# Decoder layer with recurrent mixing, cross-attention, grouped expert routing and final norm

A Trainium2 kernel in Tile, and a series of changes to it. Each change is traced through the code, then its result is given.

The dense part streams weights by DMA from `SY`, splits each value into two `F32R` parts on `S` and `V`, and multiplies on `PE` into the four `pmm` and four `psm` banks. `to_rows` then transposes the sixteen blocks of `xT` into `hn`, and router logits give every token one group of four experts and two experts in it. The expert part walks four groups of 24 weight units through ten slots; for each group it gathers token rows with a one-hot matmul, runs gate, up and down matmuls, and scatters the weighted result back into `hn`. `SP` and `PE` keep code order, while the scheduler orders the other engines, gives each tile its slot at its first write and inserts the semaphore waits. `final_norm` scales `hn` by gains that wait in borrowed weight slots, and stores the output.

## The inputs

The reference program's inputs, by name, type and shape:

~~~text
x: float32 [1, 256, 2048]
mem: float32 [1, 256, 2048]
norm_mix: float32 [1, 2048]
w_in: float32 [1, 2048, 5120]
pool_w: float32 [1, 4, 256, 256]
pool_scale: float32 [1, 1024]
hgrn_lb_logits: float32 [2, 1024]
hgrn_norm: float32 [1, 128]
w_out: float32 [1, 2048, 2048]
norm_xattn: float32 [1, 2048]
norm_mem: float32 [1, 2048]
xattn_wq: float32 [1, 2048, 2048]
xattn_wk: float32 [1, 2048, 2048]
xattn_wv: float32 [1, 2048, 2048]
xattn_wo: float32 [1, 2048, 2048]
norm_ffn: float32 [1, 2048]
router_group: float32 [1, 2048, 4]
router_expert: float32 [1, 2048, 16]
w_gate: float32 [1, 16, 2048, 512]
w_up: float32 [1, 16, 2048, 512]
w_down: float32 [1, 16, 512, 2048]
norm_final: float32 [2048]
~~~

## The kernel

This version passes the check below. Parts that the changes do not touch are left out, as marked.

~~~python
import math
from contextlib import ExitStack
import concourse.bass as bass
import concourse.tile as tile
from concourse import mybir
from concourse._compat import with_exitstack
F32 = mybir.dt.float32
F32R = mybir.dt.float32r
I32 = mybir.dt.int32
I8 = mybir.dt.int8
AF = mybir.ActivationFunctionType
OP = mybir.AluOpType
AX = mybir.AxisListType
PSUM = bass.MemoryType.PSUM
D, T, KT, HEADS, DF, NE = 2048, 256, 16, 8, 512, 16
EPS = 1e-6
WINDOWS = (2, 4, 8, 16)
LEVELS = (2, 4, 8, 16, 32, 64, 128)
CAP = 64
WARM = 6
R1, R1B, R2, RAW = 5, 1, 2, 6
SLOTS = R1 + R1B + 1 + R2 + 1
TWO63 = float(2.0 ** 63)
TINY = float(2.0 ** -60)
LAST = (slice(0, 256), slice(256, 384), slice(384, 512))
C_ID, C_ONES, C_IOTA, C_TRI, C_LOW, C_SEL, C_LEV = 0, 128, 256, 320, 448, 464, 484
C_END = C_LEV + 64 * len(LEVELS)
V_MIX, V_XA, V_MEM, V_FFN, V_FIN, V_PS, V_LB0, V_LB1, V_HN, V_END = 0, 16, 32, 48, 64, 80, 88, 96, 104, 105
@with_exitstack
def tile_layer(ctx, tc, a, out, dbg=None):
    nc = tc.nc
    V, S, G, PE, SY = nc.vector, nc.scalar, nc.gpsimd, nc.tensor, nc.sync
    mm = PE.matmul
    def f(ap):
        return ap.bitcast(F32)
    consts = ctx.enter_context(tc.tile_pool(name="consts", bufs=1))
    stat = ctx.enter_context(tc.tile_pool(name="stat", bufs=1))
    raw = ctx.enter_context(tc.tile_pool(name="raw", bufs=4))
    raws = [0]
    dense = ctx.enter_context(ExitStack())
    wp = dense.enter_context(tc.tile_pool(name="wp", bufs=3))
    act2 = dense.enter_context(tc.tile_pool(name="act2", bufs=8))
    dst = dense.enter_context(tc.tile_pool(name="dst", bufs=1))
    half1 = dense.enter_context(ExitStack())
    act1 = half1.enter_context(tc.tile_pool(name="act1", bufs=8))
    attv = dense.enter_context(ExitStack())
    kvv = attv.enter_context(tc.tile_pool(name="kvv", bufs=4))
    wx = attv.enter_context(tc.tile_pool(name="wx", bufs=2))
    kvk = attv.enter_context(tc.tile_pool(name="kvk", bufs=4))
    actB = attv.enter_context(tc.tile_pool(name="actB", bufs=KT))
    pmm = dense.enter_context(tc.tile_pool(name="pmm", bufs=4, space=PSUM))
    psm = dense.enter_context(tc.tile_pool(name="psm", bufs=4, space=PSUM))
    ctx.enter_context(tc.manual_schedule(engines={mybir.EngineType.SP, mybir.EngineType.PE}))
    now, due = [0], []
    def at(d, fn):
        due.append((now[0] + d, len(due), fn))
    def step():
        now[0] += 1
        while True:
            ready = sorted((x for x in due if x[0] <= now[0]), key=lambda x: x[:2])
            if not ready:
                return
            i = due.index(ready[0])
            due[i] = (math.inf,) + due[i][1:]
            ready[0][2]()
    def flush():
        while any(x[0] < math.inf for x in due):
            step()
    pieces, state = [], {"dma": 0, "split": 0}
    rawt, hil = {}, {}
    def add_pieces(ap, order=None):
        i = len(pieces)
        for n in order or range(ap.shape[0]):
            pieces.append(ap[n])
        return i
    def raw_tile():
        n = raws[0] % RAW
        raws[0] += 1
        if n < 4:
            return raw.tile([128, 1024], F32, name="raw")
        return raw.tile([128, 1024], F32, name="rx", bufs=2)
    def load_raw(ap):
        t = raw_tile()
        SY.dma_start(t, ap)
        return t
    def load(n):
        while state["dma"] <= min(n, len(pieces) - 1):
            i = state["dma"]
            rawt[i] = load_raw(pieces[i])
            state["dma"] += 1
    def split_ap(pool, src):
        hi = pool.tile([128, 1024], F32R, name="wh")
        lo = pool.tile([128, 1024], F32R, name="wl")
        S.activation(hi, src, AF.Copy)
        state["ins"] = V.tensor_tensor(lo, src, f(hi), op=OP.subtract).ins
        return hi, lo
    AHEAD = 2
    def weights(i):
        while state["split"] <= min(i + AHEAD, len(pieces) - 1):
            s = state["split"]
            load(s + RAW - 2)
            hil[s] = split_ap(wp, rawt.pop(s))
            state["split"] += 1
        return hil.pop(i)
    def act_tile(pool):
        return pool.tile([128, 2, T], F32R, name="act")
    def actA(kt):
        return act1 if kt < 8 else act2
    def act_scaled(dst, src, col):
        S.activation(dst[:, 0], src, AF.Copy, scale=col)
        V.scalar_tensor_tensor(dst[:, 1], src, col, f(dst[:, 0]), op0=OP.mult, op1=OP.subtract)
    def act_plain(dst, src):
        S.activation(dst[:, 0], src, AF.Copy)
        V.tensor_tensor(dst[:, 1], src, f(dst[:, 0]), op=OP.subtract)
    def mm_tile(w=512):
        return pmm.tile([128, 512], F32, name="mm")[:, :w]
    def sm_tile(w=T):
        return psm.tile([128, 512], F32, name="sm")[:, :w]
    def half_t(ps, i, xs, h, first, last):
        step()
        hi, lo = weights(i)
        for k in range(8):
            sl = slice(128 * k, 128 * k + 128)
            x = xs[8 * h + k]
            mm(ps, hi[:, sl], x.rearrange("p a t -> p (a t)"), start=first and k == 0, stop=False)
        for k in range(8):
            mm(ps[:, :T], lo[:, 128 * k:128 * k + 128], xs[8 * h + k][:, 0], start=False, stop=last and k == 7)
    def joined(dst, ps):
        V.tensor_reduce(dst, ps.rearrange("p (a t) -> p t a", a=2), AX.X, OP.add)
    def proj_t(i0, xs):
        ps = mm_tile()
        for h in range(2):
            half_t(ps, i0 + h, xs, h, h == 0, h == 1)
        return ps
    def proj_n(i0, xs):
        ps = [mm_tile() for _ in range(2)]
        for h in range(8):
# ... lines 138 to 149 left out
    def inv_rms(dst, ps, n):
        S.activation(dst, ps, AF.Ln, bias=eps, scale=1.0 / n)
        S.activation(dst, dst, AF.Exp, scale=-0.5)
    def rms_bcast(dst, sq):
        ps = sm_tile()
        mm(ps, ones, sq, start=True, stop=True)
        inv_rms(dst, ps, D)
    def rms_cols(dst, *sqs):
        ps = sm_tile(2)
        for t in range(2):
            for i, sq in enumerate(sqs):
                mm(ps[:, t:t + 1], sq[:, 128 * t:128 * t + 128], ones[:, :1], start=i == 0,
                   stop=i == len(sqs) - 1)
        inv_rms(dst, ps, D)
    def add_sq(sq, src, kt):
        t = sq if kt == 0 else dst.tile([128, T], F32, name="sqt", bufs=2)
        G.tensor_tensor(t, src, src, op=OP.mult)
        if kt:
            G.tensor_tensor(sq, sq, t, op=OP.add)
    def out_order(n_first):
        o = [(j, 1) for j in range(n_first)] + [(j, 0) for j in range(n_first)]
        return o + [(j, h) for j in range(n_first, KT) for h in (0, 1)]
# ... lines 172 to 181 left out
    vec = consts.tile([128, V_END], F32, name="vec")
# ... lines 183 to 185 left out
    tok = firsts.enter_context(tc.tile_pool(name="tok", bufs=4))
    zero = firsts.enter_context(tc.tile_pool(name="zero", bufs=1)).tile([128, T], F32, name="zero")
# ... lines 188 to 191 left out
    def load_tokens(ap):
        t = tok.tile([128, 1024], F32, name="tok")
        SY.dma_start(t, ap)
        return t
# ... lines 196 to 201 left out
    lbv = consts.tile([128, 16], F32, name="lbv")
    SY.dma_start(lbv, a["vec"][:, V_LB0:V_LB0 + 16])
    cst = consts.tile([128, C_TRI], F32, name="cst")
# ... lines 205 to 207 left out
    eps = consts.tile([128, 1], F32, name="eps")
    V.memset(eps, EPS)
    def normed(pool, load_c, gain, sq):
        xs, held = [], {}
        def src(kt):
            c, k = divmod(kt, 4)
            if k == 0 and c not in held:
                held[c] = load_c(c)
            return held[c][:, 256 * k:256 * k + 256]
        def job(kt):
            x = act_tile(pool(kt))
            act_scaled(x, src(kt), vec[:, gain + kt:gain + kt + 1])
            xs.append(x)
        return (xs, [lambda kt=kt: job(kt) for kt in range(KT)],
                [lambda kt=kt: add_sq(sq, src(kt), kt) for kt in range(KT)])
    def stats(name):
        return (dst.tile([128, T], F32, name=name + "b"), dst.tile([128, 2], F32, name=name + "c"))
    sqm = dst.tile([128, T], F32, name="sqx")
    rmb, rmc = stats("rm")
    m1, jobs, squares = normed(lambda kt: actB, lambda c: mt[c], V_MEM, sqm)
    hil[0] = [wp.tile([128, 1024], F32R, name=n) for n in ("wh", "wl")]
# ... lines 229 to 238 left out
    mark = stat.tile([128, 1], F32, name="mark")
    first = f(hil[3][1])[:, :1]
    late = G.tensor_tensor(mark, first, first, op=OP.mult)
    def behind(j):
        with tc.issue_after(late.ins):
            j()
# ... lines 245 to 249 left out
    sqx = dst.tile([128, T], F32, name="sqx")
    r1b = dst.tile([128, T], F32, name="r1b")
    h1, xt = [], {}
    def square(kt):
        c, k = divmod(kt, 4)
        if k == 0:
            xt[c] = load_tokens(a["xP"][c])
        add_sq(sqx, xt[c][:, 256 * k:256 * k + 256], kt)
    def normal(kt):
        c, k = divmod(kt, 4)
        x = act_tile(actA(kt))
        n = dst.tile([128, T], F32, name="sqt", bufs=2)
        V.scalar_tensor_tensor(n, xt[c][:, 256 * k:256 * k + 256], vec[:, V_MIX + kt:V_MIX + kt + 1], r1b,
                               op0=OP.mult, op1=OP.mult)
        S.activation(x[:, 0], n, AF.Copy)
        V.tensor_tensor(x[:, 1], n, f(x[:, 0]), op=OP.subtract)
        h1.append(x)
# ... lines 267 to 270 left out
    for j in range(KT):
        if j % 4 == 0:
            kts[j // 4] = kvk.tile([128, 1024], F32, name="kk")
# ... lines 274 to 279 left out
    for b in range(4):
        v = kvv.tile([128, 1024], F32, name="vv")
# ... lines 282 to 286 left out
    lbt = consts.tile([128, 5, 8], F32, name="lbt")
# ... lines 288 to 302 left out
    hv = mixers.enter_context(tc.tile_pool(name="hv", bufs=1, side="right"))
    v_nat = hv.tile([128, 2, 1024], F32, name="v_nat")
    hg = mixers.enter_context(tc.tile_pool(name="hg", bufs=1))
    lev = hg.tile([128, len(LEVELS) * 64], I8, name="lev")
    lev_raw = raw_tile()[:, :len(LEVELS) * 64]
    SY.dma_start(lev_raw, a["cst"][:, C_LEV:])
    V.tensor_copy(lev, lev_raw)
    for b in range(2):
# ... lines 311 to 313 left out
    def sigmoid(dst, src):
        S.activation(dst, src, AF.Exp, scale=-1.0)
        V.tensor_scalar(dst, dst, TWO63, 1.0, op0=OP.min, op1=OP.add)
        S.activation(dst, dst, AF.Ln)
        S.activation(dst, dst, AF.Exp, scale=-1.0)
    def one(name, bufs):
        return hg.tile([128, T], F32, name=name, bufs=bufs)
    def hgrn_head(h):
        base = i_h + 6 * h
        kq = hg.tile([128, 2, T], F32, name="kq", bufs=2)
        ps = proj_t(base, h1)
        x = one("pre", 3)
        joined(x, ps)
        sg = one("sg", 2)
        sigmoid(sg, x)
        V.tensor_scalar(kq[:, 0], sg, noml[:, h:h + 1], oml[:, h:h + 1], op0=OP.mult, op1=OP.add)
        V.tensor_scalar(sg, sg, oml[:, h:h + 1], lb[:, h:h + 1], op0=OP.mult, op1=OP.add)
        S.activation(sg, sg, AF.Ln)
        ca = one("ca", 2)
        for t in range(2):
            ts = slice(128 * t, 128 * t + 128)
            V.tensor_tensor_scan(ca[:, ts], ones, sg[:, ts], 0.0, OP.mult, OP.add)
        ps = proj_t(base + 2, h1)
        x = one("pre", 3)
        joined(x, ps)
        sg = one("sg", 2)
        sigmoid(sg, x)
        V.tensor_tensor(kq[:, 1], sg, x, op=OP.mult)
        gate = one("gate", 2)
        hgrn_mix(h, kq, ca, gate)
        ps = proj_t(base + 4, h1)
        x = one("pre", 3)
        joined(x, ps)
        sg = one("sg", 2)
        sigmoid(sg, x)
        V.scalar_tensor_tensor(gate, sg, vec[:, V_HN:V_HN + 1], x, op0=OP.mult, op1=OP.mult)
    def hgrn_mix(h, kq, ca, gate):
        sc = hg.tile([128, 3, 128], F32, name="sc", bufs=2)
        diag = sc[:, 0:3:2]
        def two(ap):
            return ap.rearrange("p (t n) -> p t n", t=2)
        def self_score():
            ps = sm_tile()
            for t in range(2):
                ts = slice(128 * t, 128 * t + 128)
                mm(ps[:, ts], kq[:, 0, ts], kq[:, 1, ts], start=True, stop=True)
            V.tensor_tensor(diag, two(ps), ident[:, None, :].to_broadcast([128, 2, 128]), op=OP.mult)
        xls = {}
        def scaled(li):
# ... lines 363 to 371 left out
            B = LEVELS[li]
# ... lines 373 to 381 left out
        def late(ap, B):
            if len(ap.shape) == 3:
                return ap.rearrange("p t (n b) -> p t n b", b=B)[:, :, :, B // 2:]
            return ap.rearrange("p (n b) -> p n b", b=B)[:, :, B // 2:]
        def score4(li):
            four = sm_tile(512)
            pss = [(i, four[:, 128 * (i - li):128 * (i - li) + 128]) for i in range(li, li + 4)]
            for i, ps in pss:
                xl = xls.pop(i)
                if i == len(LEVELS):
                    mm(ps, xl[:, :128], xl[:, 128:], start=True, stop=True)
                    continue
                B = LEVELS[i]
# ... lines 395 to 407 left out
        def value():
            vs = slice(128 * h, 128 * h + 128)
            po = sm_tile()
            mm(po, v_nat[:, 0, vs], sc[:, 0:2].rearrange("p a b -> p (a b)"), start=True, stop=False)
            mm(po[:, 128:], v_nat[:, 1, vs], sc[:, 2], start=False, stop=True)
            sq = one("post", 3)
            S.activation(sq, po, AF.Square)
            hold.update(po=po, sq=sq)
# ... lines 416 to 436 left out
    def pool_load(b):
        bands[b] = split_ap(wx, load_raw(a["pool"][2 * b]))[0].rearrange("p (w t n) -> p w t n", w=2, t=2)
    def pool_load2(b):
        pws[b] = split_ap(wx, load_raw(a["pool"][2 * b + 1]))
    pls = {}
    def pool_mean(g):
        b, w = divmod(g, 2)
        cnt = one("gate", 2)
        SY.dma_start(cnt, a["icnt"][g])
        pls[g] = []
        for c in range(2):
            ps = sm_tile()
            cs = slice(128 * c, 128 * c + 128)
            for n in range(4):
                t, part = divmod(n, 2)
                mm(ps, us[b, t, w][:, part, cs], bands[b][:, w, t], start=n == 0, stop=n == 3)
            pf = one("pre", 3)
            V.tensor_tensor(pf, ps, cnt, op=OP.mult)
            ph = hg.tile([128, T], F32R, name="xl", bufs=6)
            pw = hg.tile([128, T], F32R, name="e", bufs=4)
            S.activation(ph, pf, AF.Copy)
            V.tensor_tensor(pw, pf, f(ph), op=OP.subtract)
            pls[g].append((ph, pw))
    def pool_map(g):
        b, w = divmod(g, 2)
        hi, lo = pws[b]
        for d in range(2):
# ... lines 464 to 475 left out
    def means(b):
        pool_mean(2 * b)
        pool_mean(2 * b + 1)
    def maps(b):
        pool_map(2 * b)
        pool_map(2 * b + 1)
# ... lines 482 to 496 left out
    at(4, lambda: maps(1))
    xT = None
    def added(j, ps):
        for o in (0, T):
            V.tensor_tensor(xT[:, j], xT[:, j], ps[:, o:o + T], op=OP.add)
    sq2 = dst.tile([128, T], F32, name="sqx")
    h2 = []
    op, finish = {}, []
    for n, (j, h) in enumerate(o_order):
# ... lines 506 to 509 left out
        if n == 4:
            assert not any(x[0] < math.inf for x in due)
            mixers.close()
            keep = ctx.enter_context(tc.tile_pool(name="keep", bufs=1, side="right"))
            xT = keep.tile([128, KT, T], F32, name="xT")
            for c in range(4):
                SY.dma_start(xT[:, 4 * c:4 * c + 4].rearrange("p k t -> p (k t)"), a["xP"][c])
        if not first:
            finish.append(j)
        while xT is not None and finish:
            jj = finish.pop(0)
            ps = op[jj]
            added(jj, ps)
            x = act_tile(actA(jj))
            act_scaled(x, xT[:, jj], vec[:, V_XA + jj:V_XA + jj + 1])
            h2.append(x)
            add_sq(sq2, xT[:, jj], jj)
    atts = attv.enter_context(ExitStack())
    att = atts.enter_context(tc.tile_pool(name="attn", bufs=1))
    r2c = dst.tile([128, 2], F32, name="r2c")
    def q_scale():
        rms_cols(r2c, sq2)
        V.tensor_scalar(r2c, r2c, 512.0 ** -0.5, None, op0=OP.mult)
    at(4, q_scale)
    sm = [att.tile([128, 4, T], F32, name=f"sm{t}") for t in range(2)]
    red = att.tile([128, 2, 4, 4], F32, name="red")
    ksp, vsp, pTs, qts = {}, {}, {}, {}
    def k_split(h):
        ksp[h] = split_ap(wx, kts[h])
    def v_split(h):
        vsp[h] = split_ap(wx, vts[h])
# ... lines 541 to 559 left out
    def turn(h):
        pT = psm.tile([128, 2, T], F32, name="sm")
        for t in range(2):
            for m in range(2):
                PE.transpose(pT[:, m, 128 * t:128 * t + 128], sm[t][:, h, 128 * m:128 * m + 128], ident)
        p = att.tile([128, 2, 2, T], F32R, name="pT", bufs=2)
        S.activation(p[:, 0], pT, AF.Copy)
        V.tensor_tensor(p[:, 1], pT, f(p[:, 0]), op=OP.subtract)
        pTs[h] = p
    o2 = []
    def values(h):
        p = pTs[h]
        hi, lo = vsp[h]
        for j in range(4):
# ... lines 574 to 580 left out
            act_plain(x, ps)
            o2.append(x)
    k_split(0)
    for h in range(4):
        qts[h] = []
        for j in range(4):
            ps = proj_t(i_q + 2 * (4 * h + j), h2)
            q = act_tile(actB)
            qf = dst.tile([128, T], F32, name="sqt", bufs=2)
            joined(qf, ps)
            act_plain(q, qf)
            qts[h].append(q)
        if h < 3:
            at(2, lambda h=h: scores(h))
            at(3, lambda h=h: k_split(h + 1) if h < 2 else v_split(0))
            if h < 2:
                at(4, lambda h=h: turn(h))
            else:
                at(4, lambda: k_split(3))
    values(0)
# ... lines 601 to 608 left out
    order = []
    for g in range(NE // 4):
        for q in range(4):
            order += [a[n][p, q] for p in (2 * g, 2 * g + 1) for n in ("w_gate", "w_up")]
        order += [a["w_down"][p, c] for p in (2 * g, 2 * g + 1) for c in range(4)]
    rings, parts, units, taken = {}, [0], [], [0]
    slots, kept = [0], []
    def slot():
        while slots[0] % SLOTS in kept:
            slots[0] += 1
        n = slots[0] % SLOTS
        slots[0] += 1
        if n == R1 + R1B:
            return [raw.tile([128, 1024], F32, name="raw") for _ in range(4)], None
        if n == SLOTS - 1:
            t = keep.tile([128, KT, T], F32, name="xT").rearrange("p k t -> p (k t)")
        else:
            r = "ring1" if n < R1 else "ring1b" if n < R1 + R1B else "ring2"
            t = rings[r].tile([128, 4096], F32, name="wpiece")
        return [t[:, 1024 * i:1024 * i + 1024] for i in range(4)], t
    def fetch(n, halves=False):
        while parts[0] < min(n, 2 * len(order)):
            i, h = divmod(parts[0], 2)
            parts[0] += 1
            if h == 0:
                units.append(slot())
            quarters, whole = units[i]
            if i == len(order) - 1:
                if h == 1:
                    for c in LAST:
                        SY.dma_start(whole[:, 8 * c.start:8 * c.stop], a["w_last"][:, 8 * c.start:8 * c.stop])
            elif whole is None:
                for j in (2 * h, 2 * h + 1):
                    SY.dma_start(quarters[j].rearrange("p (k n) -> p k n", n=512),
                                 order[i][:, h, 2 * (j % 2):2 * (j % 2) + 2])
            elif halves:
                SY.dma_start(whole[:, 2048 * h:2048 * h + 2048].rearrange("p (k n) -> p k n", n=512), order[i][:, h])
            elif h == 0:
                SY.dma_start(whole.rearrange("p (s k n) -> p s k n", s=2, n=512), order[i])
    def unit():
        i = taken[0]
# ... lines 650 to 656 left out
    sq3 = dst.tile([128, T], F32, name="sqx")
    def group_logits(g):
        for c in range(4):
            mm(pl4[32 * c:32 * c + 32], rtg[:, 4 * g + c], xT[:, 4 * g + c], start=g == 0, stop=g == 2)
    def fold_logits():
        S.activation(l4, pl4, AF.Copy)
        for t in range(2):
            mm(pl[:, t], l4[:, 128 * t:128 * t + 128], sel, start=t == 0, stop=False, skip_group_check=True)
    def logits(j):
        for t in range(2):
            mm(pl[:, t], xT[:, j, 128 * t:128 * t + 128], rtg[:, j, :20], start=False, stop=j == KT - 1,
               skip_group_check=True)
    def to_rows(j, pt=None):
        pt = sm_tile() if pt is None else pt
        for t in range(2):
            ts = slice(128 * t, 128 * t + 128)
            PE.transpose(pt[:, ts], xT[:, j, ts], ident)
        S.activation(hn[:, :, 128 * j:128 * j + 128], pt.rearrange("p (t n) -> p t n", t=2), AF.Copy)
    opened = None
    for n, (j, h) in enumerate(wo_order):
# ... lines 677 to 679 left out
        if opened is None and len(o2) == KT:
            attv.close()
            hnp = ctx.enter_context(tc.tile_pool(name="hnp", bufs=1, side="right"))
            hn = hnp.tile([128, 2, D], F32, name="hn")
            rt = ctx.enter_context(tc.tile_pool(name="route", bufs=1, side="right"))
            rings["ring1"] = ctx.enter_context(tc.tile_pool(name="ring1", bufs=R1, side="right", reuse_waits="tile"))
            dr = ctx.enter_context(tc.tile_pool(name="dr", bufs=1, space=bass.MemoryType.DRAM))
            xs = dr.tile([128, KT, T], F32, name="xs")
            opened = n
        if n == KT - 1:
            half1.close()
            rings["ring1b"] = ctx.enter_context(tc.tile_pool(name="ring1b", bufs=R1B, side="right", reuse_waits="tile"))
        if n == KT + 1:
            rtd = dense.enter_context(tc.tile_pool(name="rtd", bufs=1))
            rtr = rtd.tile([128, KT, 20], F32, name="rtr")
            SY.dma_start(rtr.rearrange("p k n -> p (k n)"), a["rt"])
            rtg = rtd.tile([128, KT, 32], F32, name="rtg")
            G.memset(rtg, 0.0)
            V.tensor_tensor(rtg[:, :, :20], rtr, vec[:, V_FFN:V_FFN + KT, None].to_broadcast([128, KT, 20]),
                            op=OP.mult)
            trior = dst.tile([128, 256], F32R, name="rmb")
            cst2 = rtd.tile([128, C_LEV - C_TRI], F32, name="cst2")
            SY.dma_start(cst2, a["cst"][:, C_TRI:C_LEV])
            low, sel = cst2[:, 128:144], cst2[:, 144:164]
            S.activation(trior[:, :128], ones, AF.Copy)
            S.activation(trior[:, 128:], cst2[:, :128], AF.Copy)
            l4 = dst.tile([128, T], F32, name="r1b")
            pl4 = sm_tile()
            pl = sm_tile(40).rearrange("p (t n) -> p t n", t=2)
        if h == 1:
            if j % 2 and j < KT - 1:
                at(2, lambda j=j: SY.dma_start(xs[:, j - 1:j + 1], xT[:, j - 1:j + 1]))
            if j < KT - 1:
                add_sq(sq3, xT[:, j], j)
                if j < 12:
                    if j % 4 == 3:
                        at(2, lambda j=j: group_logits(j // 4))
                    if j == 11:
                        at(3, fold_logits)
                else:
                    at(2, lambda j=j: logits(j))
            else:
                sql = dst.tile([128, T], F32, name="sqt", bufs=2)
                S.activation(sql, xT[:, j], AF.Square)
        if opened is not None:
            early = min(1 + 3 * (n - opened + 1) // 7, 2 * R1 if n <= KT else 2 * (R1 + R1B))
            fetch(early if n < 2 * KT - 3 else 2 * (R1 + R1B) + 2, halves=True)
    flush()
    for j in range(2):
        to_rows(j)
    logits(KT - 1)
    r3c = stat.tile([128, 2], F32, name="r3c")
    rms_cols(r3c, sq3, sql)
    for j in range(2, 8):
        to_rows(j)
    sets = rt.tile([128, 10, 4], F32, name="sets")
    V.tensor_copy(sets, pl.rearrange("p t (s e) -> p (t s) e", e=4))
    gt, eq = (rtd.tile([128, 10, 4, 4], F32, name=n) for n in ("gt", "eq"))
# ... lines 738 to 742 left out
    place = rt.tile([128, 2, 5, 4], F32, name="place")
    V.tensor_reduce(place.rearrange("p t s e -> p (t s) e"), gt, AX.X, OP.add)
    ohg = rt.tile([128, 2, 4], F32, name="ohg")
    V.tensor_scalar(ohg, place[:, :, 0], 0.0, None, op0=OP.is_equal)
    pe = place[:, :, 1:5]
    def each(ap):
        return ap[:, :, :, None].to_broadcast([128, 2, 4, 4])
    mask = rtd.tile([128, 2, 4, 4], F32R, name="mask")
# ... lines 751 to 755 left out
    mm(pk[:, 16:], ones_r, masks[:, :16], start=False, stop=True, skip_group_check=True)
    pos = rt.tile([128, 2, NE], F32, name="pos")
    placed = V.scalar_tensor_tensor(pos.rearrange("p t e -> p (t e)"), pk, 1.0, f(masks), op0=OP.add, op1=OP.mult)
    to_rows(8)
    pn = sm_tile(16)
    mm(pn, ones_r, masks[:, :16], start=True, stop=False)
    mm(pn, ones_r, masks[:, 16:], start=False, stop=True)
    for j in range(9, KT):
        to_rows(j)
    most, mosti = rt.tile([128, 1], F32, name="most"), rt.tile([128, 1], I32, name="mosti")
    with tc.issue_after(placed.ins):
# ... lines 767 to 769 left out
    def rows_split(q, i):
        t = raw.tile([128, 2, 2, 256], F32R, name="rx", bufs=2)
        o = 512 * q + 256 * i
        src = hn[:, :, o:o + 256]
        S.activation(t[:, 0], src, AF.Copy)
        V.tensor_tensor(t[:, 1], src, f(t[:, 0]), op=OP.subtract)
        return t
    with tc.high_priority(), tc.issue_after(masked.ins):
        splits = [rows_split(0, i) for i in range(2)]
    def weights_of():
        scratch, used = ew.tile([128, 512], F32, name="yl"), [0]
        def small(n):
            used[0] += n
            return scratch[:, used[0] - n:used[0]]
        val, top = small(40).rearrange("p (s e) -> p s e", e=4), small(10).rearrange("p (t s) -> p t s", t=2)
        tops = top.rearrange("p t s -> p (t s)")[:, :, None]
        V.tensor_reduce(tops, sets, AX.X, OP.max)
        sec, two = small(40).rearrange("p (s e) -> p s e", e=4), small(10).rearrange("p (t s) -> p t s", t=2)
        V.scalar_tensor_tensor(sec, place.rearrange("p t s e -> p (t s) e"), 1.0, sets, op0=OP.is_equal, op1=OP.mult)
        V.tensor_reduce(two.rearrange("p t s -> p (t s)")[:, :, None], sec, AX.X, OP.add)
        V.tensor_tensor(val, sets, tops.to_broadcast([128, 10, 4]), op=OP.subtract)
        V.tensor_tensor(two, two, top, op=OP.subtract)
        eg, c1, c2 = (small(8).rearrange("p (t g) -> p t g", t=2) for _ in range(3))
        pg = small(2)
        for t in range(2):
            r = r3c[:, t:t + 1]
            S.activation(eg[:, t], val[:, 5 * t], AF.Exp, scale=r, accum_out=pg[:, t:t + 1])
            S.activation(c2[:, t], two[:, t, 1:], AF.Exp, scale=r)
        V.tensor_scalar(c1, c2, 1.0, None, op0=OP.add)
        V.tensor_tensor(c1, c1, pg[:, :, None].to_broadcast([128, 2, 4]), op=OP.mult)
        V.reciprocal(c1, c1)
        V.tensor_tensor(c1, c1, ohg, op=OP.mult)
        V.tensor_tensor(c2, c2, c1, op=OP.mult)
        comb, more = rt.tile([128, 2, NE], F32, name="comb"), small(32).rearrange("p (t g e) -> p t g e", t=2, g=4)
        c4 = comb.rearrange("p t (g e) -> p t g e", e=4)
        V.scalar_tensor_tensor(c4, pe, 0.0, each(c1), op0=OP.is_equal, op1=OP.mult)
        V.scalar_tensor_tensor(more, pe, 1.0, each(c2), op0=OP.is_equal, op1=OP.mult)
        V.tensor_tensor(c4, c4, more, op=OP.add)
        return comb
    rings["ring2"] = ctx.enter_context(tc.tile_pool(name="ring2", bufs=R2, reuse_waits="tile"))
    ew = ctx.enter_context(tc.tile_pool(name="ew", bufs=1, reuse_waits="tile"))
    pms = ctx.enter_context(tc.tile_pool(name="pms", bufs=2, space=PSUM, reuse_waits="tile"))
    pdn = ctx.enter_context(tc.tile_pool(name="pdn", bufs=2, space=PSUM, reuse_waits="tile"))
    pgu = ctx.enter_context(tc.tile_pool(name="pgu", bufs=4, space=PSUM, reuse_waits="tile"))
    xe = ew.tile([128, 2, T], F32, name="sg", bufs=2)
    G.tensor_copy(xe, xT[:, KT - 2:])
    fetch(2 * (SLOTS - 1))
    SY.dma_start(xs[:, KT - 2:], xe)
    fetch(2 * SLOTS)
    HS = (slice(0, 64), slice(64, 128))
    ssq = rt.tile([128, 2, 6], F32, name="ssq")
    def square_sum(t, i, c):
        junk = ew.tile([128, DF], F32, name="sg", bufs=2)[:, :c.stop - c.start]
        S.activation(junk, hn[:, t, c], AF.Square, accum_out=ssq[:, t, i:i + 1])
    def gain_rows(c, quarters):
        d = quarters[2 + c % 2][:, :512].rearrange("p (k n) -> p k n", n=128)
        for k in range(4):
            S.activation(d[:, k], ident, AF.Copy, scale=vec[:, V_FIN + 4 * c + k:V_FIN + 4 * c + k + 1])
        ps = pdn.tile([128, 512], F32, name="dn")
        mm(ps, ones, d.rearrange("p k n -> p (k n)"), start=True, stop=True)
        g = quarters[c // 2][:, 512 * (c % 2):512 * (c % 2) + 512]
        S.activation(g, ps, AF.Copy)
        return g
    def gains(c):
        for t in range(2):
            G.tensor_tensor(fo[:, t, 512 * c:512 * c + 512], hn[:, t, 512 * c:512 * c + 512], gain[c], op=OP.mult)
    def final_norm(fo, gain, n, gained):
        tot, r = (rt.tile([128, 2], F32, name=x, bufs=2) for x in ("tot", "fin"))
        V.tensor_reduce(tot, ssq[:, :, :n], AX.X, OP.add)
        inv_rms(r, tot, D)
        for t, c, e in ((0, 0, S), (1, 2, V), (0, 1, S), (0, 2, V), (0, 3, V), (1, 0, S), (1, 3, V), (1, 1, V)):
            o, x, rc = fo[:, t, 512 * c:512 * c + 512], hn[:, t, 512 * c:512 * c + 512], r[:, t:t + 1]
            if c not in gained:
                V.scalar_tensor_tensor(o, x, rc, gain[c], op0=OP.mult, op1=OP.mult)
            elif e is S:
                S.activation(o, o, AF.Copy, scale=rc)
            else:
                V.tensor_scalar(o, o, rc, None, op0=OP.mult)
            (S if e is S else SY).dma_start(out[:, t, 512 * c:512 * c + 512], o)
    def onehot(g):
        oh = ew.tile([128, 2, 256], F32R, name="oh")
        for t in range(2):
            V.tensor_tensor(oh[:, t].rearrange("p (s n) -> p s n", s=4),
                            iota[:, None, :].to_broadcast([128, 4, 64]),
                            pos[:, t, 4 * g:4 * g + 4, None].to_broadcast([128, 4, 64]), op=OP.is_equal)
        return oh
    def gather(h, q, i, oh, ps):
        hl = splits.pop(0)
        ps = ps.rearrange("p (j n) -> p j n", j=2)
        for j in range(2):
            sl = slice(128 * j, 128 * j + 128)
            for n in range(4):
                t, part = divmod(n, 2)
                mm(ps[:, j], hl[:, part, t, sl], oh[:, t], start=n == 0, stop=n == 3)
        k = V_FFN + 4 * q + 2 * i
        V.tensor_tensor(h[:, 2 * i:2 * i + 2], ps, vec[:, k:k + 2, None].to_broadcast([128, 2, 256]), op=OP.mult)
        gathers[0] += 1
        if gathers[0] < 2 * NE - 1:
            splits.append(rows_split(*divmod((gathers[0] + 1) % 8, 2)))
    gathers = [0]
    def slots_of(g, b, oh):
        cw = pms.tile([128, 512], F32, name="ms")
        for s in range(2):
            for t in range(2):
                o = 128 * b + 64 * s
                mm(cw[HS[s], 0:2], f(oh[:, t, o:o + 64]), cr[:, t, 4 * g + 2 * b + s], start=t == 0, stop=t == 1)
        cwt = rt.tile([128, 3], F32, name="cwt", bufs=4)
        V.tensor_copy(cwt[:, 0:2], cw[:, 0:2])
        V.tensor_scalar(cwt[:, 2:3], cw[:, 1:2], -1.0, None, op0=OP.mult)
        pt = pms.tile([128, 4, 128], F32, name="ms")
        for t in range(2):
            PE.transpose(pt[:, t], f(oh[:, t, 128 * b:128 * b + 128]), ident)
        ocT = ew.tile([128, T], F32R, name="ocT", bufs=2)
        V.tensor_copy(ocT, pt[:, 0:2].rearrange("p a b -> p (a b)"))
        return cwt, ocT
    def hidden(pg, pu, cwt):
        sg = ew.tile([128, DF], F32, name="sg", bufs=2)
        S.activation(sg, pg, AF.Exp, scale=cwt[:, 2:3])
        V.tensor_scalar(sg, sg, TWO63, 1.0, op0=OP.min, op1=OP.add)
        S.activation(sg, sg, AF.Ln)
        S.activation(sg, sg, AF.Exp, scale=-1.0)
        V.scalar_tensor_tensor(sg, pg, cwt[:, 1:2], sg, op0=OP.mult, op1=OP.mult)
        V.scalar_tensor_tensor(sg, pu, cwt[:, 1:2], sg, op0=OP.mult, op1=OP.mult)
        return sg
    def new_h():
        return ew.tile([128, 4, 256], F32, name="hgT", bufs=2)
    def scatter(ocT, last, c, cols, yh, yl):
        w = cols.stop - cols.start
        n = 1 if w == 512 else 2
        o = 512 * c + cols.start
        for t0 in range(0, 2, n):
            ps = pms.tile([128, 512], F32, name="ms")[:, :n * w].rearrange("p (t n) -> p t n", t=n)
            for i in range(n):
                to = ocT[:, 128 * (t0 + i):128 * (t0 + i) + 128]
                mm(ps[:, i], to, yh, start=True, stop=False)
                mm(ps[:, i], to, yl, start=False, stop=True)
            x = hn[:, t0:t0 + n, o:o + w]
            V.tensor_tensor(x, x, ps, op=OP.add)
            if last:
                for t in range(t0, t0 + n):
                    square_sum(t, sums[c, cols.start], slice(o, o + w))
    sums = {k: i for i, k in enumerate([(0, 0), (1, 0), (2, 0)] + [(3, c.start) for c in LAST])}
    with tc.issue_after(placed.ins):
        oh = onehot(0)
    hs = {0: new_h()}
    for i in range(2):
        gather(hs[0], 0, i, oh, pms.tile([128, 512], F32, name="ms"))
    comb = weights_of()
    cr = rt.tile([128, 2, NE, 2], F32, name="cr")
    V.tensor_copy(cr[:, :, :, 0], comb)
    V.tensor_copy(cr[:, :, :, 1], r3c[:, :, None].to_broadcast([128, 2, NE]))
    before, gain = [], None
    for g in range(NE // 4):
        acc = [[pgu.tile([128, 512], F32, name="gu") for _ in range(2)] for _ in range(2)]
        sgs = [None, None]
        for q in range(4):
            h = hs.pop(q)
            more = [] if q == 3 or q + 1 in hs else [0, 1]
            if more:
                hs[q + 1] = new_h()
            for b in range(2):
                for ps in acc[b]:
# ... lines 932 to 937 left out
                    if before:
                        scatter(*before.pop())
                    if more:
                        gather(hs[q + 1], q + 1, more.pop(0), oh, pms.tile([128, 512], F32, name="ms"))
                    if g == NE // 4 - 1 and taken[0] % SLOTS == R1 + R1B and gain is None:
                        spare = slot()[0]
                        fo = slot()[1].rearrange("p (t n) -> p t n", t=2)
                        gain, kept[:] = [], [R1 + R1B, R1 + R1B + 1]
                    if g == NE // 4 - 1 and q == 3:
                        gain.append(gain_rows(len(gain), spare))
                if q == 3:
                    sgs[b] = hidden(*acc[b], places[b][0])
            if q == 2:
                places = [slots_of(g, b, oh) for b in range(2)]
        more = []
        if g < NE // 4 - 1:
            oh = onehot(g + 1)
            more = [(q, i) for q in range(2) for i in range(2)]
        def gather_next():
            if more:
                q, i = more.pop(0)
                if i == 0:
                    hs[q] = new_h()
                gather(hs[q], q, i, oh, pgu.tile([128, 512], F32, name="gu"))
        def turned(b, pool, name):
            pt = pgu.tile([128, 512], F32, name="gu").rearrange("p (a b) -> p a b", a=4)
            for k in range(4):
                PE.transpose(pt[:, k], sgs[b][:, 128 * k:128 * k + 128], ident)
            hT = pool.tile([128, 1024] if name == "hgT" else [128, 512], F32, name=name, bufs=2)
            hT = hT[:, :512].rearrange("p (a b) -> p a b", a=4)
            S.activation(hT, pt, AF.Copy)
            return hT
        end = g == NE // 4 - 1
        hT = turned(0, ew, "sg")
        for b in range(2):
            last = end and b == 1
            cwt, ocT = places[b]
            gather_next()
            for c in range(4):
                w = unit()
                for cols in LAST if last and c == 3 else (slice(0, 512),):
                    ps = pdn.tile([128, 512], F32, name="dn")[:, cols]
                    for k in range(4):
                        for s in range(2):
                            mm(ps[HS[s]], hT[:, k, HS[s]], w(s, k, cols) if last and c == 3 else w(s, k),
                               start=k == 0, stop=k == 3)
                    if before:
                        scatter(*before.pop())
                    if last and 0 < c < 3:
                        gains(c - 1)
                    if last and c == 3 and cols.start == 0:
                        gains(2)
                    if cols.start == 256:
                        yh, yl = (ew.tile([128, 1024], F32R, name="hgT", bufs=2)[:, cols] for _ in range(2))
                    else:
                        yh, yl = (ew.tile([128, 512], F32R, name=n)[:, cols] for n in ("yh", "yl"))
                    S.activation(yh, ps, AF.Copy, scale=cwt[:, 0:1])
                    V.scalar_tensor_tensor(yl, ps, cwt[:, 0:1], f(yh), op0=OP.mult, op1=OP.subtract)
                    before.append((ocT, last, c, cols, yh, yl))
                    if c == 1 and not last:
                        gather_next()
                if b == 0 and c == (2 if end else 3):
                    hT1 = turned(1, ew, "hgT" if end else "sg")
            hT = hT1
    scatter(*before.pop())
    final_norm(fo, gain, 6, (0, 1, 2))
    def overflow():
        co = rt.tile([128, 2, NE], F32, name="ohr")
        V.tensor_scalar(co, pos, float(CAP) + 0.5, None, op0=OP.is_gt)
        V.tensor_tensor(co, co, comb, op=OP.mult)
        cd = dr.tile([NE // 2, 2, T], F32, name="cd")
        cT = ew.tile([16, T], F32, name="yh")
        for t in range(2):
            ps = pms.tile([128, 512], F32, name="ms")
            PE.transpose(ps[:16, :128], co[:, t], ident)
            V.tensor_copy(cT[:, 128 * t:128 * t + 128], ps[:16, :128])
        SY.dma_start(cd.rearrange("a b t -> (a b) t"), cT)
        h8 = rings["ring1"].tile([128, 4096], F32, name="wpiece").rearrange("p (k t) -> p k t", t=T)
        SY.dma_start(h8, xs)
        ps = pgu.tile([128, 512], F32, name="gu")[:, :T]
        for kt in range(KT):
            sq = ew.tile([128, T], F32, name="sg", bufs=2)
            S.activation(sq, h8[:, kt], AF.Square)
            mm(ps, ones, sq, start=kt == 0, stop=kt == KT - 1)
        r3b = ew.tile([128, T], F32, name="yl")
# ... lines 1023 to 1026 left out
        with tc.For_i(0, NE // 2, 1) as e:
            def w8(name, q, s):
                t = rings["ring1"].tile([128, 4096], F32, name="wpiece").rearrange("p (q k n) -> p q k n", q=2, k=4)
                for i in range(2):
                    SY.dma_start(t[:, i], a[name][bass.ds(e, 1), q + i, :, s].rearrange("o p k f -> (o p) k f"))
                return [t[:, 0], t[:, 1]]
            for s in range(2):
                cb = ew.tile([128, T], F32, name="ocT", bufs=2)
                SY.dma_start(cb, cd[bass.ds(e, 1), s].partition_broadcast(128))
                hd = [raw.tile([128, 1024], F32, name="raw")[:, :512].rearrange("p (k t) -> p k t", t=T)
                      for _ in range(2)]
                for name in ("w_gate", "w_up"):
                    ws = w8(name, 0, s) + w8(name, 2, s)
                    for ft in range(4):
                        ps = pms.tile([128, 512], F32, name="ms")[:, :T]
# ... lines 1042 to 1045 left out
                        if name == "w_gate":
                            sg = ew.tile([128, T], F32, name="sg", bufs=2)
                            sigmoid(sg, ps)
                            V.tensor_tensor(sg, sg, cb, op=OP.mult)
                            V.tensor_tensor(h, sg, ps, op=OP.mult)
                        else:
                            V.tensor_tensor(h, h, ps, op=OP.mult)
                for c in range(4):
# ... lines 1054 to 1056 left out
                    for t in range(2):
                        ps = pms.tile([128, 512], F32, name="ms")
# ... lines 1059 to 1065 left out
        whole = rings["ring1"].tile([128, 4096], F32, name="wpiece")
        quarters = [raw.tile([128, 1024], F32, name="raw") for _ in range(4)]
# ... lines 1068 to 1097 left out
def _still(w):
    import numpy as np
    k, n = w.shape
    return np.ascontiguousarray(
        w.reshape(2, 8, 128, n // 128, 128).transpose(3, 0, 2, 1, 4)).reshape(n // 64, 128, 1024)
def _moving(w):
    import numpy as np
    k, n = w.shape
    return np.ascontiguousarray(
        w.reshape(8, 2, 128, n // 512, 512).transpose(3, 0, 2, 1, 4)).reshape(n // 64, 128, 1024)
def _arrays(inp):
    import numpy as np
    A = {k: np.asarray(v) for k, v in inp.items()}
    def cols(g):
        return g.reshape(-1, 128).T
# ... lines 1113 to 1124 left out
    r = {"xP": x, "vec": vec, "rt": rt, "cst": cst, "pool": np.stack([band, pw], 1).reshape(4, 128, 1024), "icnt": icnt, "memT": m,
         "w_u": _moving(w_in[:, :1024]), "w_i": _moving(w_in[:, 3072:4096]), "w_h": _still(w_h),
         "w_k": _still(A["xattn_wk"][0]), "w_out": _still(A["w_out"][0]), "w_q": _still(A["xattn_wq"][0]),
         "w_v": _moving(A["xattn_wv"][0]), "w_o": _still(A["xattn_wo"][0]),
         "w_gate": A["w_gate"][0].reshape(NE // 2, 2, 4, 4, 128, DF).transpose(0, 2, 4, 1, 3, 5),
         "w_up": A["w_up"][0].reshape(NE // 2, 2, 4, 4, 128, DF).transpose(0, 2, 4, 1, 3, 5),
         "w_down": A["w_down"][0].reshape(NE // 2, 2, 4, 128, 4, 512).transpose(0, 4, 3, 1, 2, 5)}
    wl = r["w_down"][-1, 3].reshape(128, 8, 512)
    r["w_last"] = np.concatenate([wl[:, :, c].reshape(128, -1) for c in LAST], 1)
    return {k: np.ascontiguousarray(v) for k, v in r.items()}
def kernel(**inputs):
# ... lines 1136 to 1140 left out
    aps = {k[3:-5]: nc.dram_tensor(k, v.shape, mybir.dt.from_np(v.dtype), kind="ExternalInput").ap()
           for k, v in arrays.items()}
    out = nc.dram_tensor("out_0_dram", (128, 2, D), F32, kind="ExternalOutput").ap()
# ... lines 1144 to 1149 left out
~~~

## The check

Each version is built for the chip and then run in the instruction-level simulator with its race detector on. The run must end, and the outputs must be finite and agree with the reference within bounds. A version can fail by a data race (a PSUM bank conflict among them), a semaphore race, a deadlock, NaN or inf, wrong values, a read of memory that it has not written, or a refusal by the build. The simulator fills memory that was never written with NaN and refuses most reads of bytes that still belong to an earlier tile. Tile gives a tile its slot at its first write; tiles of one tag take their slots in the order in which the code first writes them, while other ready work may be reordered; a deadlock over slots is found when the kernel is built.

## Change 1, to the kernel above

~~~diff
--- before.py
+++ after.py
@@ -760,7 +760,7 @@
     pn = sm_tile(16)
     mm(pn, ones_r, masks[:, :16], start=True, stop=False)
     mm(pn, ones_r, masks[:, 16:], start=False, stop=True)
-    for j in range(9, KT):
+    for j in range(8, KT):
         to_rows(j)
     most, mosti = rt.tile([128, 1], F32, name="most"), rt.tile([128, 1], I32, name="mosti")
     with tc.issue_after(placed.ins):
~~~

The last transpose loop now starts at column block 8 instead of 9, while the earlier `to_rows(8)` call stays. Two things are to be checked: whether every write of block 8 into `hn` carries the same values and precedes every read of that block, and whether the four `psm` slots can serve one more `sm_tile()` while `pn` waits for its reader.

`to_rows(8)` transposes `xT[:, 8]` into a `psm` tile, and `S.activation` copies that tile to `hn[:, :, 1024:1152]`. Between the two calls stand only the two matmuls into `pn`, which write PSUM, so both calls copy the same values. The earliest reads of `hn` are `rows_split(0, i)`, columns 0 to 511. Block 8 is first read by `rows_split(2, 0)`, columns 1024 to 1279, which is queued after the third `gather`. Both writes precede it in the code, so the read depends on the second copy. The refill of `xT` in `fetch(2 * SLOTS)` also stands later and waits for every accessor of the old tile, the added transposes included.

Each `sm_tile()` takes one of the four `psm` slots. `pn` keeps one, which leaves three for the loop, now eight tiles long. A loop tile is filled by two transposes and emptied by one `S.activation`, and that copy waits for nothing that follows on `PE`. Every slot wait therefore points at earlier work, and three slots serve the eight tiles without a circle.

Verdict: it passes the check.

Result: the version passed the check.

## Change 2, on top of change 1

~~~diff
--- before.py
+++ after.py
@@ -612,10 +612,8 @@
             order += [a[n][p, q] for p in (2 * g, 2 * g + 1) for n in ("w_gate", "w_up")]
         order += [a["w_down"][p, c] for p in (2 * g, 2 * g + 1) for c in range(4)]
     rings, parts, units, taken = {}, [0], [], [0]
-    slots, kept = [0], []
+    slots = [0]
     def slot():
-        while slots[0] % SLOTS in kept:
-            slots[0] += 1
         n = slots[0] % SLOTS
         slots[0] += 1
         if n == R1 + R1B:
@@ -725,10 +723,10 @@
             early = min(1 + 3 * (n - opened + 1) // 7, 2 * R1 if n <= KT else 2 * (R1 + R1B))
             fetch(early if n < 2 * KT - 3 else 2 * (R1 + R1B) + 2, halves=True)
     flush()
+    logits(KT - 1)
+    r3c = stat.tile([128, 2], F32, name="r3c")
     for j in range(2):
         to_rows(j)
-    logits(KT - 1)
-    r3c = stat.tile([128, 2], F32, name="r3c")
     rms_cols(r3c, sq3, sql)
     for j in range(2, 8):
         to_rows(j)
@@ -756,7 +754,6 @@
     mm(pk[:, 16:], ones_r, masks[:, :16], start=False, stop=True, skip_group_check=True)
     pos = rt.tile([128, 2, NE], F32, name="pos")
     placed = V.scalar_tensor_tensor(pos.rearrange("p t e -> p (t e)"), pk, 1.0, f(masks), op0=OP.add, op1=OP.mult)
-    to_rows(8)
     pn = sm_tile(16)
     mm(pn, ones_r, masks[:, :16], start=True, stop=False)
     mm(pn, ones_r, masks[:, 16:], start=False, stop=True)
@@ -775,7 +772,7 @@
         V.tensor_tensor(t[:, 1], src, f(t[:, 0]), op=OP.subtract)
         return t
     with tc.high_priority(), tc.issue_after(masked.ins):
-        splits = [rows_split(0, i) for i in range(2)]
+        firsts2 = [rows_split(0, i) for i in range(2)]
     def weights_of():
         scratch, used = ew.tile([128, 512], F32, name="yl"), [0]
         def small(n):
@@ -808,13 +805,11 @@
         return comb
     rings["ring2"] = ctx.enter_context(tc.tile_pool(name="ring2", bufs=R2, reuse_waits="tile"))
     ew = ctx.enter_context(tc.tile_pool(name="ew", bufs=1, reuse_waits="tile"))
+    pgu = ctx.enter_context(tc.tile_pool(name="pgu", bufs=4, space=PSUM, reuse_waits="tile"))
+    pdn = ctx.enter_context(tc.tile_pool(name="pdn", bufs=2, space=PSUM, reuse_waits="tile"))
     pms = ctx.enter_context(tc.tile_pool(name="pms", bufs=2, space=PSUM, reuse_waits="tile"))
-    pdn = ctx.enter_context(tc.tile_pool(name="pdn", bufs=2, space=PSUM, reuse_waits="tile"))
-    pgu = ctx.enter_context(tc.tile_pool(name="pgu", bufs=4, space=PSUM, reuse_waits="tile"))
-    xe = ew.tile([128, 2, T], F32, name="sg", bufs=2)
-    G.tensor_copy(xe, xT[:, KT - 2:])
     fetch(2 * (SLOTS - 1))
-    SY.dma_start(xs[:, KT - 2:], xe)
+    SY.dma_start(xs[:, KT - 2:], xT[:, KT - 2:])
     fetch(2 * SLOTS)
     HS = (slice(0, 64), slice(64, 128))
     ssq = rt.tile([128, 2, 6], F32, name="ssq")
@@ -845,7 +840,7 @@
                 S.activation(o, o, AF.Copy, scale=rc)
             else:
                 V.tensor_scalar(o, o, rc, None, op0=OP.mult)
-            (S if e is S else SY).dma_start(out[:, t, 512 * c:512 * c + 512], o)
+            SY.dma_start(out[:, t, 512 * c:512 * c + 512], o)
     def onehot(g):
         oh = ew.tile([128, 2, 256], F32R, name="oh")
         for t in range(2):
@@ -853,9 +848,9 @@
                             iota[:, None, :].to_broadcast([128, 4, 64]),
                             pos[:, t, 4 * g:4 * g + 4, None].to_broadcast([128, 4, 64]), op=OP.is_equal)
         return oh
-    def gather(h, q, i, oh, ps):
-        hl = splits.pop(0)
-        ps = ps.rearrange("p (j n) -> p j n", j=2)
+    def gather(h, q, i, oh, hl=None):
+        hl = hl or rows_split(q, i)
+        ps = pms.tile([128, 2, 256], F32, name="ms")
         for j in range(2):
             sl = slice(128 * j, 128 * j + 128)
             for n in range(4):
@@ -863,10 +858,6 @@
                 mm(ps[:, j], hl[:, part, t, sl], oh[:, t], start=n == 0, stop=n == 3)
         k = V_FFN + 4 * q + 2 * i
         V.tensor_tensor(h[:, 2 * i:2 * i + 2], ps, vec[:, k:k + 2, None].to_broadcast([128, 2, 256]), op=OP.mult)
-        gathers[0] += 1
-        if gathers[0] < 2 * NE - 1:
-            splits.append(rows_split(*divmod((gathers[0] + 1) % 8, 2)))
-    gathers = [0]
     def slots_of(g, b, oh):
         cw = pms.tile([128, 512], F32, name="ms")
         for s in range(2):
@@ -913,7 +904,7 @@
         oh = onehot(0)
     hs = {0: new_h()}
     for i in range(2):
-        gather(hs[0], 0, i, oh, pms.tile([128, 512], F32, name="ms"))
+        gather(hs[0], 0, i, oh, firsts2[i])
     comb = weights_of()
     cr = rt.tile([128, 2, NE, 2], F32, name="cr")
     V.tensor_copy(cr[:, :, :, 0], comb)
@@ -938,11 +929,11 @@
                     if before:
                         scatter(*before.pop())
                     if more:
-                        gather(hs[q + 1], q + 1, more.pop(0), oh, pms.tile([128, 512], F32, name="ms"))
+                        gather(hs[q + 1], q + 1, more.pop(0), oh)
                     if g == NE // 4 - 1 and taken[0] % SLOTS == R1 + R1B and gain is None:
                         spare = slot()[0]
                         fo = slot()[1].rearrange("p (t n) -> p t n", t=2)
-                        gain, kept[:] = [], [R1 + R1B, R1 + R1B + 1]
+                        gain = []
                     if g == NE // 4 - 1 and q == 3:
                         gain.append(gain_rows(len(gain), spare))
                 if q == 3:
@@ -958,9 +949,9 @@
                 q, i = more.pop(0)
                 if i == 0:
                     hs[q] = new_h()
-                gather(hs[q], q, i, oh, pgu.tile([128, 512], F32, name="gu"))
+                gather(hs[q], q, i, oh)
         def turned(b, pool, name):
-            pt = pgu.tile([128, 512], F32, name="gu").rearrange("p (a b) -> p a b", a=4)
+            pt = pms.tile([128, 4, 128], F32, name="ms")
             for k in range(4):
                 PE.transpose(pt[:, k], sgs[b][:, 128 * k:128 * k + 128], ident)
             hT = pool.tile([128, 1024] if name == "hgT" else [128, 512], F32, name=name, bufs=2)
~~~

The change drops `kept`, transposes block 8 once, splits rows inside `gather`, moves its and `turned`'s PSUM tiles to `pms`, reorders the PSUM pools and `logits`, and stores `xT` and outputs directly from `SY`. Two things are to be checked: whether the two `ms` slots are emptied before each reuse, and whether no later `slot()` call claims the storage of `spare` or `fo` before its last read.

`gather`, `slots_of`, `scatter` and `turned` each fill an `ms` tile on `PE` and read it out inside the same call, on `V` or, in `turned`, by `S.activation`. In `slots_of` both reads of `cw` stand before the first transpose into `pt`. None of these `ms` tiles waits for a reader that the code places later, so two slots are enough.

`SLOTS` is 10. Units 0 to 75 have slots when group 3, units 72 to 95, reaches `taken[0]` 76. `spare` takes slot 6, four `raw` tiles, and `fo` slot 7. Units 76 to 93 take 8, 9, 0 to 9 and 0 to 5; nothing is skipped, so unit 94, `w_down` at `c` 2, gets slot 6 again.

`spare[0]` and `spare[1]` keep the four gains; the other two `raw` slots go to unit 94's first half. The DMA into its third quarter waits on `SY`, and the `c` 2 matmuls wait for it on `PE`. They must run to free the first half. `gains(1)` must free `spare[0]`, but it reads `hn` after the `c` 1 `scatter`, whose matmuls stand behind on `PE`. `spare[1]` is held until `final_norm`. The circle is closed.

Verdict: it deadlocks.

Result: the version deadlocked.

~~~text
DeadlockException: Deadlock detected!
Tile raw_9888 (needed by I-9892, InstDMACopy from kernel.py::640) is waiting for a slot of tag 'raw' (without tag= or offset=, a tile's tag is its name) of pool 'raw' (bufs=4); all of that tag's slots are held by raw_9483, raw_9484, raw_9886, raw_9887.
If the tiles on a line above must be live at the same time, raise bufs= for their tag or give some of them another tag.
  line 1135, in kernel: with tile.TileContext(nc) as tc:
~~~

## Change 3, to the kernel above

~~~diff
--- before.py
+++ after.py
@@ -808,13 +808,11 @@
         return comb
     rings["ring2"] = ctx.enter_context(tc.tile_pool(name="ring2", bufs=R2, reuse_waits="tile"))
     ew = ctx.enter_context(tc.tile_pool(name="ew", bufs=1, reuse_waits="tile"))
+    pgu = ctx.enter_context(tc.tile_pool(name="pgu", bufs=4, space=PSUM, reuse_waits="tile"))
+    pdn = ctx.enter_context(tc.tile_pool(name="pdn", bufs=2, space=PSUM, reuse_waits="tile"))
     pms = ctx.enter_context(tc.tile_pool(name="pms", bufs=2, space=PSUM, reuse_waits="tile"))
-    pdn = ctx.enter_context(tc.tile_pool(name="pdn", bufs=2, space=PSUM, reuse_waits="tile"))
-    pgu = ctx.enter_context(tc.tile_pool(name="pgu", bufs=4, space=PSUM, reuse_waits="tile"))
-    xe = ew.tile([128, 2, T], F32, name="sg", bufs=2)
-    G.tensor_copy(xe, xT[:, KT - 2:])
     fetch(2 * (SLOTS - 1))
-    SY.dma_start(xs[:, KT - 2:], xe)
+    SY.dma_start(xs[:, KT - 2:], xT[:, KT - 2:])
     fetch(2 * SLOTS)
     HS = (slice(0, 64), slice(64, 128))
     ssq = rt.tile([128, 2, 6], F32, name="ssq")
@@ -845,7 +843,7 @@
                 S.activation(o, o, AF.Copy, scale=rc)
             else:
                 V.tensor_scalar(o, o, rc, None, op0=OP.mult)
-            (S if e is S else SY).dma_start(out[:, t, 512 * c:512 * c + 512], o)
+            SY.dma_start(out[:, t, 512 * c:512 * c + 512], o)
     def onehot(g):
         oh = ew.tile([128, 2, 256], F32R, name="oh")
         for t in range(2):
~~~

The change opens the PSUM pools in the order `pgu`, `pdn`, `pms`, stores the last two blocks of `xT` to `xs` without the copy `xe`, and issues all output DMAs from `SY`. Two things are to be checked: whether the store to `xs` has read `xT` before `fetch(2 * SLOTS)` refills that slot, and whether the reordered pools' first writes wait for earlier users of their banks.

`fetch(2 * (SLOTS - 1))` asks for 18 halves, units 0 to 8, and `fetch(2 * SLOTS)` adds unit 9, for which `slot()` makes a tile named `xT` in `keep`, a pool with `bufs=1`. The store of `xT[:, KT - 2:]` stands between them. The new tile gets the slot at its first write, after every accessor of the old `xT` is done, and the store is now one of these. The refill so waits for the store's completion semaphore, not merely for its place on `SY`. The store needs only the finished `xT`, so that wait ends.

`pgu`, `pdn` and `pms` hold 4, 2 and 2 tiles of 2 KiB, eight banks in either order, as many as the Trainium skill gives in "PSUM — Partial Sum Buffer"; only bank numbers move. A first write waits until the bank's earlier tile is released. For a `to_rows` tile that is its `S.activation`, which depends on transposes already issued on `PE`. The eight output stores read disjoint slices of `fo`, each after its own writer, and `SY` waits for that writer.

Verdict: it passes the check.

Result: the version passed the check.

## Change 4, on top of change 3

~~~diff
--- before.py
+++ after.py
@@ -725,10 +725,10 @@
             early = min(1 + 3 * (n - opened + 1) // 7, 2 * R1 if n <= KT else 2 * (R1 + R1B))
             fetch(early if n < 2 * KT - 3 else 2 * (R1 + R1B) + 2, halves=True)
     flush()
+    logits(KT - 1)
+    r3c = stat.tile([128, 2], F32, name="r3c")
     for j in range(2):
         to_rows(j)
-    logits(KT - 1)
-    r3c = stat.tile([128, 2], F32, name="r3c")
     rms_cols(r3c, sq3, sql)
     for j in range(2, 8):
         to_rows(j)
@@ -760,7 +760,7 @@
     pn = sm_tile(16)
     mm(pn, ones_r, masks[:, :16], start=True, stop=False)
     mm(pn, ones_r, masks[:, 16:], start=False, stop=True)
-    for j in range(9, KT):
+    for j in range(8, KT):
         to_rows(j)
     most, mosti = rt.tile([128, 1], F32, name="most"), rt.tile([128, 1], I32, name="mosti")
     with tc.issue_after(placed.ins):
@@ -775,7 +775,7 @@
         V.tensor_tensor(t[:, 1], src, f(t[:, 0]), op=OP.subtract)
         return t
     with tc.high_priority(), tc.issue_after(masked.ins):
-        splits = [rows_split(0, i) for i in range(2)]
+        firsts2 = [rows_split(0, i) for i in range(2)]
     def weights_of():
         scratch, used = ew.tile([128, 512], F32, name="yl"), [0]
         def small(n):
@@ -851,9 +851,9 @@
                             iota[:, None, :].to_broadcast([128, 4, 64]),
                             pos[:, t, 4 * g:4 * g + 4, None].to_broadcast([128, 4, 64]), op=OP.is_equal)
         return oh
-    def gather(h, q, i, oh, ps):
-        hl = splits.pop(0)
-        ps = ps.rearrange("p (j n) -> p j n", j=2)
+    def gather(h, q, i, oh, hl=None):
+        hl = hl or rows_split(q, i)
+        ps = pms.tile([128, 2, 256], F32, name="ms")
         for j in range(2):
             sl = slice(128 * j, 128 * j + 128)
             for n in range(4):
@@ -861,10 +861,6 @@
                 mm(ps[:, j], hl[:, part, t, sl], oh[:, t], start=n == 0, stop=n == 3)
         k = V_FFN + 4 * q + 2 * i
         V.tensor_tensor(h[:, 2 * i:2 * i + 2], ps, vec[:, k:k + 2, None].to_broadcast([128, 2, 256]), op=OP.mult)
-        gathers[0] += 1
-        if gathers[0] < 2 * NE - 1:
-            splits.append(rows_split(*divmod((gathers[0] + 1) % 8, 2)))
-    gathers = [0]
     def slots_of(g, b, oh):
         cw = pms.tile([128, 512], F32, name="ms")
         for s in range(2):
@@ -911,7 +907,7 @@
         oh = onehot(0)
     hs = {0: new_h()}
     for i in range(2):
-        gather(hs[0], 0, i, oh, pms.tile([128, 512], F32, name="ms"))
+        gather(hs[0], 0, i, oh, firsts2[i])
     comb = weights_of()
     cr = rt.tile([128, 2, NE, 2], F32, name="cr")
     V.tensor_copy(cr[:, :, :, 0], comb)
@@ -936,7 +932,7 @@
                     if before:
                         scatter(*before.pop())
                     if more:
-                        gather(hs[q + 1], q + 1, more.pop(0), oh, pms.tile([128, 512], F32, name="ms"))
+                        gather(hs[q + 1], q + 1, more.pop(0), oh)
                     if g == NE // 4 - 1 and taken[0] % SLOTS == R1 + R1B and gain is None:
                         spare = slot()[0]
                         fo = slot()[1].rearrange("p (t n) -> p t n", t=2)
@@ -956,9 +952,9 @@
                 q, i = more.pop(0)
                 if i == 0:
                     hs[q] = new_h()
-                gather(hs[q], q, i, oh, pgu.tile([128, 512], F32, name="gu"))
+                gather(hs[q], q, i, oh)
         def turned(b, pool, name):
-            pt = pgu.tile([128, 512], F32, name="gu").rearrange("p (a b) -> p a b", a=4)
+            pt = pms.tile([128, 4, 128], F32, name="ms")
             for k in range(4):
                 PE.transpose(pt[:, k], sgs[b][:, 128 * k:128 * k + 128], ident)
             hT = pool.tile([128, 1024] if name == "hgT" else [128, 512], F32, name=name, bufs=2)
~~~

The change moves `logits(KT - 1)` ahead of two `to_rows` calls, starts the last transpose loop at block 8, calls `rows_split` inside `gather`, and takes the PSUM tiles of `gather` and `turned` from `pms`. Two things are to be checked: whether each `ms` tile is read out before its slot is needed again, and whether each `rows_split` finds a free `rx` slot and `hn` rows still valid for its group.

Outside `overflow`, which the change leaves alone, every `ms` tile now belongs to one call of `gather`, `slots_of`, `scatter` or `turned`, which fills it on `PE` and reads it out before it returns. `gather` and `scatter` read with `V.tensor_tensor`, `slots_of` reads `cw` twice before its transposes into `pt`, and `turned` reads with `S.activation`. That copy writes a third `sg` tile in `turned(0, ew, "sg")`, whose slot is freed by the transposes of `sgs[0]` just issued. Every wait of these calls for one of the two `ms` slots points back in the code.

`firsts2` fills both `rx` slots. The third `gather` splits into the slot of the first, whose eight matmuls stand earlier on `PE`, and each later split follows by the same distance of two. For the values in `hn`, all eight gathers of a group stand before its down loop, and its first `scatter` stands inside that loop. A `scatter` scales by `cwt[:, 0:1]`, taken from `comb`, which `ohg` zeroes outside a token's own group. Scatters of earlier groups add zero to the rows that matter, because `mask`, which `ohg` also zeroes there, leaves a token no entry in those groups' `oh` and so none in `ocT`.

Verdict: it passes the check.

Result: the version passed the check.

## Change 5, on top of change 4

~~~diff
--- before.py
+++ after.py
@@ -756,7 +756,6 @@
     mm(pk[:, 16:], ones_r, masks[:, :16], start=False, stop=True, skip_group_check=True)
     pos = rt.tile([128, 2, NE], F32, name="pos")
     placed = V.scalar_tensor_tensor(pos.rearrange("p t e -> p (t e)"), pk, 1.0, f(masks), op0=OP.add, op1=OP.mult)
-    to_rows(8)
     pn = sm_tile(16)
     mm(pn, ones_r, masks[:, :16], start=True, stop=False)
     mm(pn, ones_r, masks[:, 16:], start=False, stop=True)
@@ -936,7 +935,7 @@
                     if g == NE // 4 - 1 and taken[0] % SLOTS == R1 + R1B and gain is None:
                         spare = slot()[0]
                         fo = slot()[1].rearrange("p (t n) -> p t n", t=2)
-                        gain, kept[:] = [], [R1 + R1B, R1 + R1B + 1]
+                        gain = []
                     if g == NE // 4 - 1 and q == 3:
                         gain.append(gain_rows(len(gain), spare))
                 if q == 3:
~~~

The change deletes the `to_rows(8)` call after `placed`, and sets only `gain` where `kept` was also filled with two slot numbers. Two things are to be checked: whether the remaining `to_rows` calls write all sixteen column blocks of `hn` before they are read, and whether `slot()` hands out no storage of `spare` or `fo` to a weight unit before `final_norm` has finished with it.

`to_rows` still runs over `range(2)`, `range(2, 8)` and `range(8, KT)`, that is 2 + 6 + 8 = 16 blocks, and each column block of `hn` is filled once. All three loops stand before the first `rows_split`, so the deleted call leaves no gap.

`kept` now stays an empty list, and the `while` in `slot()` never skips. At `taken[0]` 76 units 0 to 75 have slots; `spare` takes slot 6 and `fo` slot 7. Units 76 to 93 take 8, 9, 0 to 9 and 0 to 5, and unit 94 comes to slot 6, four more tiles of `raw`, whose `bufs` is 4.

`spare[0]` and `spare[1]` hold the gains. Unit 94's first half takes the two slots that `gain_rows` used as scratch, and the DMA for the second half finds none. Its matmuls, `c` 2 of the last `b`, wait for that DMA. Only they free the first half. `spare[0]` needs `gains(1)`, which needs the `c` 1 `scatter`, placed behind those matmuls on `PE`. `spare[1]` needs `final_norm`, later still. No slot can be released.

Verdict: it deadlocks.

Result: the version deadlocked.

~~~text
DeadlockException: Deadlock detected!
Tile raw_9888 (needed by I-9892, InstDMACopy from kernel.py::642) is waiting for a slot of tag 'raw' (without tag= or offset=, a tile's tag is its name) of pool 'raw' (bufs=4); all of that tag's slots are held by raw_9483, raw_9484, raw_9886, raw_9887.
If the tiles on a line above must be live at the same time, raise bufs= for their tag or give some of them another tag.
  line 1137, in kernel: with tile.TileContext(nc) as tc:
~~~
